# A change to a kernel

A Trainium2 kernel in raw Bass. Each change is traced through the code before it is run; then its result is given, and at the end why.

## The inputs

From the reference program:

~~~python
D_MODEL = 1024
BATCH = 1
SEQ = 512
DEPTH = 2
DEC_BATCH = 8
DEC_SEQ = 8
PAST_LEN = 4096
PAGE_SIZE = 128
N_AB = (DEPTH + 1) // 2
N_C = DEPTH // 2
D_A = D_MODEL // 2
POOL_WINDOWS = (2, 4, 8, 16)
N_POOL_GROUPS = len(POOL_WINDOWS)
POOL_GROUP = D_A // N_POOL_GROUPS
POOL_BUF = max(POOL_WINDOWS) - 1
D_B = D_MODEL // 2
CONV_K = 31
CONV_BUF = CONV_K - 1
D_C = D_MODEL
H_C = 8
CHUNK = 128
D_FF = 2816
FFN_K = 3
FFN_BUF = FFN_K - 1
EPS = 1e-6
kernel_name = "pool_conv_sgu_hybrid_step"
_drawn_inputs = setup_inputs
def setup_inputs(seed: int = 0) -> dict:
    key = jax.random.key(seed)
    ks = jax.random.split(key, 32)
    f32 = jnp.float32
    def nrm(k, shape, scale):
        return jax.random.normal(k, shape, f32) * scale
    return {
        "x_prompt": nrm(ks[0], (BATCH, SEQ, D_MODEL), 1.0),
        "x_sample": nrm(ks[1], (DEC_BATCH, DEC_SEQ, D_MODEL), 1.0),
        "state_pool": nrm(ks[2], (N_AB, DEC_BATCH, POOL_BUF, D_A), 1.0),
        "state_conv": nrm(ks[3], (N_AB, DEC_BATCH, CONV_BUF, D_B), 0.5),
        "state_ffn": nrm(ks[4], (DEPTH, DEC_BATCH, FFN_BUF, 2 * D_FF), 1.0),
        "mix_norm": 1.0 + nrm(ks[5], (DEPTH, D_MODEL), 0.02),
        "w_in_ab": nrm(ks[6], (N_AB, D_MODEL, D_A + 2 * D_B), D_MODEL ** -0.5),
        "pool_w": nrm(ks[7], (N_AB, N_POOL_GROUPS, POOL_GROUP, POOL_GROUP), POOL_GROUP ** -0.5),
        "pool_scale": 0.5 + nrm(ks[8], (N_AB, D_A), 0.05),
        "conv_w": nrm(ks[9], (N_AB, CONV_K, D_B), CONV_K ** -0.5),
        "conv_b": nrm(ks[10], (N_AB, D_B), 0.02),
        "conv_norm_g": 1.0 + nrm(ks[11], (N_AB, D_B), 0.02),
        "conv_norm_b": nrm(ks[12], (N_AB, D_B), 0.02),
        "w_out_ab": nrm(ks[13], (N_AB, D_A + D_B, D_MODEL), (D_A + D_B) ** -0.5),
        "w_in_c": nrm(ks[14], (N_C, D_MODEL, 2 * D_C), D_MODEL ** -0.5),
        "sgu_norm_g": 1.0 + nrm(ks[15], (N_C, D_C), 0.02),
        "sgu_norm_b": nrm(ks[16], (N_C, D_C), 0.02),
        "sgu_w": nrm(ks[17], (N_C, H_C, CHUNK, CHUNK), 0.5 * CHUNK ** -0.5),
        "sgu_bias": 1.0 + nrm(ks[18], (N_C, H_C, CHUNK), 0.1),
        "w_out_c": nrm(ks[19], (N_C, D_C, D_MODEL), D_C ** -0.5),
        "ffn_norm": 1.0 + nrm(ks[20], (DEPTH, D_MODEL), 0.02),
        "w_up": nrm(ks[21], (DEPTH, D_MODEL, 2 * D_FF), D_MODEL ** -0.5),
        "ffn_conv_w": nrm(ks[22], (DEPTH, FFN_K, 2 * D_FF), FFN_K ** -0.5),
        "ffn_conv_b": nrm(ks[23], (DEPTH, 2 * D_FF), 0.02),
        "w_down": nrm(ks[24], (DEPTH, D_FF, D_MODEL), D_FF ** -0.5),
        "final_norm": 1.0 + nrm(ks[25], (D_MODEL,), 0.02),
    }
def setup_inputs(seed=0):
    import zlib
    import numpy as np
    out = dict(_drawn_inputs(seed))
    spreads = {}
    factors = {'conv_b': 3.019,
     'conv_norm_g': 5.11,
     'conv_norm_b': 6.106,
     'sgu_norm_g': 23.207,
     'sgu_norm_b': 23.243,
     'ffn_conv_b': 3.2,
     'final_norm': 22.058,
     'pool_scale': 4.872,
     'ffn_norm': 2.768,
     'sgu_bias': 3.212}
    for name, (base, spread) in spreads.items():
        noise = np.random.default_rng([zlib.crc32(name.encode()), seed]).standard_normal(out[name].shape)
        drawn = base * np.exp(spread * noise) if base else spread * noise
        out[name] = __import__('jax').numpy.asarray(drawn.astype(out[name].dtype))
    for name, factor in factors.items():
        out[name] = (out[name] * factor).astype(out[name].dtype)
    return out
~~~

## The kernel

This version passes the check below. Parts that the changes do not touch are left out, as marked.

~~~python
from contextlib import ExitStack
import concourse.bass as bass
from concourse import mybir
F32 = mybir.dt.float32
F32R = mybir.dt.float32r
ALU = mybir.AluOpType
ACT = mybir.ActivationFunctionType
P = 128
PSUM_BANK = 512
WINDOWS = (2, 4, 8, 16)
def hybrid_trunk(nc, x, params, w_in_ab, pool_w, w_out_ab, w_in_c, w_out_c, w_up, w_down, gate_w, gate_bias,
                 gate_w_samples, pool_state, conv_state, ffn_state, state_pool, state_conv, y_prompt, y_sample,
                 pool_prompt, pool_old, pool_new, conv_prompt, conv_old, conv_new, sgu_v_prompt, sgu_v_sample,
                 ffn_rows):
    _, PR, D = y_prompt.shape
    NS, DS, _ = y_sample.shape
    SM = NS * DS
    T = PR + SM
    HALF = T // 2
    KD = D // P
    DH = D // 2
    KH = DH // P
    KF = w_down.shape[3] // P
    GROUPS = ((0, 8), (8, 8), (16, KF - 16))
    PB = state_pool.shape[2]
    CB = state_conv.shape[2]
    TAPS = CB + 1
    PE_TAPS = 10
    V_TAPS = TAPS - PE_TAPS
    FB = ffn_state.shape[3] // NS
    FK = FB + 1
    CH = PR // P
    EPS = 1e-6
    RT = CH + 1
# ... lines 35 to 39 left out
    AT = {pk: n for n, pk in enumerate(ORDER)}
    BANK = (0, 1, 2, 3, 0, 2, 4, 5, 6, 7, 0, 2, 4, 5, 1, 6, 7, 0, 2, 3, 4, 5, 1, 7, 6, 4, 2, 3)
    HALF_OF = [n % 8 for n in range(24)] + [4, 5, 6, 7]
# ... lines 43 to 66 left out
    RAW = {}
    RAW_SLOT, RAW_COUNT, RAW_FREES = [], [], []
    def raw_tile(slot, frees, unit=None):
# ... lines 70 to 76 left out
    for layer in range(2):
# ... lines 78 to 91 left out
    for c, u in enumerate(PAIR_UNIT):
# ... lines 93 to 96 left out
    def tiles_of(u):
        if U_OUT0 <= u < U_FFN0:
            return KH
        for f in U_FFN:
            for b, (_, n), fast in zip(U_GROUP, GROUPS, FAST):
                if not fast and f + b + 2 * n <= u < f + b + 2 * n + KD:
                    return n
        return KD
# ... lines 105 to 110 stand in the diff
        PC[name] = at
        at += n
    NP0 = PC["conv_w"]
    NPAR = at
    GL = CB + PR + NS * (CB + DS)
    XL = PB + PR + NS * (PB + DS)
    UL = FB + PR + NS * (FB + DS)
    BK = T - HALF + NS * FB
    HB = PR - HALF
    yp_rows = y_prompt.rearrange("b (r p) d -> p (b r) d", p=P)
    ys_rows = y_sample.rearrange("s t d -> (s t) d")
    with ExitStack() as ctx:
        def sb(name, shape, dt=F32):
            return ctx.enter_context(nc.sbuf_tensor(name, shape, dt))
        def sem(name):
            return ctx.enter_context(nc.semaphore(name))
        ctx.enter_context(nc.allow_non_contiguous_dma(reason="small state rows"))
        X = sb("residual", [P, KD, T])
        xh = sb("x_hi", [P, KD, T], F32R)
        xl = sb("x_lo", [P, KD, T], F32R)
        w_raw = [sb(f"w_raw{s}", [P, KD * P]) for s in range(2)]
        w_hi = [sb(f"w_hi{s}", [P, KD * P], F32R) for s in range(4)]
        w_lo = [sb(f"w_lo{s}", [P, KD * P], F32R) for s in range(4)]
        par = sb("params", [P, NPAR])
        state_T = sb("ffn_state_T", [P, 2, 2 * KF, NS * FB])
        ident = sb("ident", [P, P])
        ones = sb("ones", [P, P])
        rstd = sb("rstd", [P, T])
        sq = sb("squares", [P, 2, T])
        sqacc = sb("squares_sum", [P, T])
        poolw = sb("pool_w_sb", [P, KH, P])
        eps = sb("eps", [P, 1])
        table = sb("table", [P, 8])
        std = sb("std", [P, RT])
        rinv = sb("rinv", [P, RT])
# ... lines 146 to 148 left out
        at = -(-nc.sbuf_base // 32) * 32
# ... lines 150 to 153 left out
        hh, hl = placed("h_hi", 0, KD, T), placed("h_lo", KD * T, KD, T)
# ... lines 155 to 178 left out
        new_x = sqacc[:, 0:KH * SM].rearrange("p (a b) -> p a b", a=KH)
        new_glu = sqacc[:, KH * SM:2 * KH * SM].rearrange("p (a b) -> p a b", a=KH)
# ... lines 181 to 184 left out
        stash = cut(F1, (FB + NS * FB), 2 * KF)
        F2 = F1 + (FB + NS * FB) * 2 * KF
        back_raw = cut(F2, KD // 2, HALF)
        F3 = F2 + KD // 2 * HALF
        raw_more = cut(F3, 2, KD * P)
        F4 = F3 + 2 * KD * P
# ... lines 191 to 196 stand in the diff
            at = up[:, j, k:k + 1]
            return bass.AP(at.tensor, at.offset, [[HIDDEN + ARENA, P], [HALF, 2], [1, BK]])
        V = cut(0, KD, T)
        U = cut(KD * T, KD, T)
        v_rows = [cut(F3 + i * RT * P, RT, P) for i in range(2)]
        rstd_v = cut(F3 + 2 * RT * P, T)
        gate_w_T = cut(F4, KD, P)
        gate_b = cut(F4 + KD * P, KD, P)
        block_w = cut(F2, KD, SM)[0:SM]
        PS = ctx.enter_context(nc.psum_tensor("psum", [P, 8, PSUM_BANK], F32))
        acc = lambda slot: PS[:, 2 * slot:2 * slot + 2, 0:HALF]
        S0, S1, M0, M1 = 4, 5, 6, 7
# ... lines 209 to 213 left out
        raws = [w_raw[0][:, :], w_raw[1][:, :], raw_more[:, 0, :], raw_more[:, 1, :]]
# ... lines 215 to 218 left out
        raw_ready = [sem(f"raw_ready{q}") for q in range(4)]
        hi_ready, lo_ready, unit_done, acc_free = sem("w_hi_ready"), sem("w_lo_ready"), sem("unit_done"), sem("acc_free")
# ... lines 221 to 223 left out
        sq_ready, sq_added = sem("sq_ready"), sem("sq_added")
        var_mm, std_ready, rinv_ready, diag_ready = sem("var_mm"), sem("std_ready"), sem("rinv_ready"), sem("diag_ready")
        bc_mm, rstd_ready = sem("bc_mm"), sem("rstd_ready")
# ... lines 227 to 231 left out
        wx_ready, win_step, d_ready = sem("window_x_ready"), sem("win_step"), sem("d_ready")
        pool_scale_ready = sem("pool_scale_ready")
        pool_mm, hh_ready, h_lo_ready = sem("pool_mm"), sem("hh_ready"), sem("h_lo_ready")
        ya_read, ya_hi, ya_ready = sem("ya_read"), sem("ya_hi"), sem("ya_ready")
        mean_mm, cent_ready = sem("mean_mm"), sem("cent_ready")
        csq_ready, csq_added = sem("csq_ready"), sem("csq_added")
        cn_ready, cs_ready = sem("cn_ready"), sem("cs_ready")
        st_out = sem("st_out")
        tap0_ready, tap1_ready, tap_ready = sem("tap0_ready"), sem("tap1_ready"), sem("tap_ready")
        blk_hi, blk_sum, blk_step, blk_ready = sem("block_hi"), sem("block_sum"), sem("block_step"), sem("block_ready")
        w_sum_pool, w_sum = sem("w_sum_pool"), sem("w_sum")
        p1_ready, m_step = sem("p1_ready"), sem("m_step")
        silu_ready, h_ready, pad_ready, stash_ready = sem("silu_ready"), sem("h_ready"), sem("pad_ready"), sem("stash_ready")
        st_ffn, gw_ready = sem("st_ffn"), sem("gate_w_ready")
        vsum = sem("vsum")
        vsq_ready, vsq_added = sem("vsq_ready"), sem("vsq_added")
# ... lines 248 to 254 stand in the diff
        def pcol(name, i):
            if isinstance(i, int):
                return par[:, PC[name] + i:PC[name] + i + 1]
            return par[:, bass.ds(i + PC[name], 1)]
        @block.sync
        def _(sp):
            def load(r, src):
                slot = RAW_SLOT[r]
                earlier = [q for q in range(r) if RAW_SLOT[q] == slot]
                if earlier:
                    sp.wait_ge(lo_ready, RAW_FREES[earlier[-1]])
                sp.dma_start(raws[slot][:, 0:src.shape[1]], src).then_inc(raw_ready[slot], 16)
            for k in range(KD):
                sp.dma_start(X[:, k, :], x[:, k, :]).then_inc(ld_x[k], 16)
# ... lines 269 to 283 left out
            for layer in range(2):
# ... lines 285 to 289 left out
                for (t0, n), rb in zip(GROUPS, R_GROUP):
                    r0 = R_FFN[layer] + rb
                    for t in range(2 * n):
                        if rb == 0 and t == 2 and layer == 0:
                            sp.wait_ge(conv_whole, KH)
                            sp.wait_ge(conv_samples, KH)
                            sp.wait_ge(st_out, 16 * 4)
                        if rb == 0 and t == 2 and layer == 1:
                            sp.wait_ge(vn_ready, KD)
                            sp.wait_ge(z_mm, KD)
                            sp.wait_ge(st_v[0], 16 * KD)
                            sp.wait_ge(st_v[1], 16 * KD)
# ... lines 302 to 313 stand in the diff
            sp.wait_ge(st_v[0], 16 * KD)
            sp.wait_ge(st_v[1], 16 * KD)
            sp.wait_ge(st_y, 16 * RT)
        @block.tensor
        def _(pe):
            def products(q, k, r_at, nk, rh, rl, first, final, slot=None, lo=None):
                for n, (w, r) in enumerate(((w_hi, rh), (w_hi, rl), (w_lo, rh))):
                    if n == 2 and lo is not None:
                        pe.wait_ge(lo_ready, lo + 1)
                    for half in range(2):
                        last = nc.tensor.matmul(PS[:, 2 * (q % 2 if slot is None else slot) + half, 0:HALF], w[q][:, k * P:(k + 1) * P],
# ... lines 325 to 327 left out
            def weights(u, free=None):
                pe.wait_ge(lo_ready, u + 1)
# ... lines 330 to 333 left out
            def unit(q, u, nk, rh, rl, ready=None, base=0, middle=None, r0=0, order=None, free=None):
                weights(u, free)
                order = order or range(nk)
                for at, k in enumerate(order):
                    if ready is not None:
                        pe.wait_ge(ready, base + at + 1)
                    last = products(q, k, r0 + k, nk, rh, rl, at == 0, at == nk - 1)
                    if middle is not None and at == nk // 2:
                        middle()
                last.then_inc(unit_done, 1)
            def two_units(u, nk, rh, rl, ready, base):
                for q in range(2):
                    weights(u + q)
                    for k in range(nk - 1):
                        if q == 0:
                            pe.wait_ge(ready, base + k + 1)
                        products((u + q) % 4, k, k, nk, rh, rl, k == 0, False)
# ... lines 351 to 361 stand in the diff
                pe.wait_ge(diag_ready, r + 1)
                nc.tensor.matmul(PS[:, M0, 0:PR], ones[:, :], diag[:, 0:CH, :], start=True, stop=True)
                nc.tensor.matmul(PS[:, M1, 0:SM], ones[:, :], diag[:, CH, P - SM:P], start=True, stop=True)\
                    .then_inc(bc_mm, 1)
            def norm_sums(n, r, bank=S0, at=0):
                pe.wait_ge(sq_added, (KD - 1) * (n + 1))
                if n == 0:
                    pe.wait_ge(const_ready, 1)
                row_sums(sqacc, bank=bank, at=at).then_inc(var_mm, 1)
            def first_products(q, k):
                if k == 0:
                    pe.wait_ge(hi_ready, q + 1)
                pe.wait_ge(xl_ready, k + 1)
                last = products(q, k, k, KD, xh, xl, k == 0, k == KD - 1, lo=q if k == 0 else None)
                if k == KD - 1:
                    last.then_inc(unit_done, 1)
            def third_unit():
                pe.wait_ge(lo_ready, U_IN0 + 3)
                for k in range(KD):
# ... lines 381 to 384 left out
                    last = products(2, k, k, KD, xh, xl, k == 0, k == KD - 1, 2)
# ... lines 386 to 393 left out
            def conv_taps(c):
# ... lines 395 to 399 left out
                for n in range(PE_TAPS):
                    k = V_TAPS + n
                    pe.wait_ge(tap_w_ready, PE_TAPS * c + n + 1)
                    last = nc.tensor.matmul(PS[:, S0, 0:PR], tap_w[:, n, :], glu[:, c, k:k + PR],
# ... lines 404 to 416 left out
            def conv_mean(c):
                for half in range(2):
                    last = nc.tensor.matmul(PS[:, M0 + half, 0:HALF], ones[:, :],
# ... lines 420 to 446 left out
            for c in range(KH):
                last = conv_mean(c)
# ... lines 449 to 466 left out
            def block_products(ud, nk, blocks):
                half_of_hidden = {1: B11, 5: T1, 2: B21, 3: B22, 6: T2, 7: T3, 4: T4}
                for n, (p, kind) in enumerate(ORDER):
# ... lines 470 to 481 left out
                    for k in range(nk):
                        if block not in (B11, T1):
                            pe.wait_ge(blk_ready, blocks + 2 * nk + 5 * k + block - 1)
                        for a, (ws, rs) in enumerate(((w_hi, bh), (w_hi, bl), (w_lo, bh))):
                            last = nc.tensor.matmul(PS[:, BANK[n], 0:HALF], ws[w][:, cols + k * P:cols + (k + 1) * P],
# ... lines 487 to 489 left out
            def ffn(layer):
                n = 2 * layer + 1
                r = (2, 5)[layer]
                for g, ((t0, nt), ub) in enumerate(zip(GROUPS, U_GROUP)):
                    u0 = U_FFN[layer] + ub
                    ud = u0 + 2 * nt
                    if g == 0:
                        unit(0, u0, KD, xh, xl, xl_ready, KD * n)
                        norm_sums(n, r)
                        def middle():
# ... lines 500 to 502 left out
                        unit(1, u0 + 1, KD, xh, xl, middle=middle)
                    else:
                        unit(0, u0, KD, xh, xl, free=u0 - MS + FREED_AT[AT[3, 5]] + 1)
                        unit(1, u0 + 1, KD, xh, xl)
                    unit(2, u0 + 2, KD, xh, xl)
                    unit(3, u0 + 3, KD, xh, xl)
                    plain_units(u0 + 4, KD, xh, xl, 2 * nt - 4)
# ... lines 510 to 528 stand in the diff
            def middle1():
                spread(3)
            unit(1, U_IN1 + 1, KD, xh, xl, middle=middle1)
            unit(2, U_IN1 + 2, KD, xh, xl)
            unit(3, U_IN1 + 3, KD, xh, xl)
            plain_units(U_IN1 + 4, KD, xh, xl, KD - 4)
            def v_turn(m):
# ... lines 536 to 542 left out
                nc.tensor.transpose(PS[0:SM, M1, 0:P], V[:, m, PR:T], ident[:, :]).then_inc(v_T, 1)
# ... lines 544 to 555 left out
            def v_mean():
                pe.wait_ge(vsum, KD - 1)
                for half in range(2):
                    last = nc.tensor.matmul(PS[:, S0 + half, 0:HALF], ones[:, :],
# ... lines 560 to 571 left out
            unit(0, uu, KD, xh, xl, middle=v_mean)
            unit(1, uu + 1, KD, xh, xl)
            unit(2, uu + 2, KD, xh, xl, middle=v_var)
            spread(4)
            for m in range(3, KD):
                unit(m % 4, uu + m, KD, xh, xl, middle=lambda: turn_and_gate(2 * (m - 3)))
                if m < KD - 1:
                    turn_and_gate(2 * (m - 3) + 1)
            two_units(U_OUT1, KD, hh, hl, h_lo_ready, H_MIX[1])
            unit(2, U_OUT1 + 2, KD, hh, hl)
            unit(3, U_OUT1 + 3, KD, hh, hl)
            plain_units(U_OUT1 + 4, KD, hh, hl, KD - 4)
# ... lines 584 to 597 stand in the diff
            def split_n(u, done=None):
                if u >= N_UNITS:
                    return
                slot, nk, raw = u % 4, tiles_of(u), RAW[u]
                act.wait_ge(raw_ready[RAW_SLOT[raw]], RAW_COUNT[raw] * 16)
                if u >= 4:
                    act.wait_ge(unit_done, u - 3 if done is None else done)
                nc.scalar.activation(w_hi[slot][:, 0:nk * P], raws[RAW_SLOT[raw]][:, 0:nk * P], ACT.Copy).then_inc(hi_ready, 1)
            def norm_in(n, m, r, gname, gi):
                gain_hi(n, m, gname, gi)
                square(n, m, r)
            def gain_hi(n, m, gname, gi):
                act.wait_ge(*((ld_x[m], 16) if n == 0 else (acc_free, X_FINAL[n] + m + 1)))
                nc.scalar.activation(xh[:, m, :], X[:, m, :], ACT.Identity, bias=0.0,
                                     scale=pcol(gname, gi)).then_inc(xh_ready, 1)
            def square(n, m, r):
                if m == 0:
                    if r:
                        act.wait_ge(var_mm, r)
                        act.wait_ge(bc_mm, r)
                    if n == 1:
                        act.wait_ge(st_out, 16 * 4)
                elif m >= 3:
                    act.wait_ge(sq_added, (KD - 1) * n + m - 2)
                if n == 0 and m == 0:
                    nc.scalar.activation(PS[:, M0:M1 + 1, 0:HALF], halves(X[:, m, :]), ACT.Square).then_inc(sq_ready, 1)
                    return
                dst = sqacc[:, :] if m == 0 else sq[:, m % 2, :]
                nc.scalar.activation(dst, X[:, m, :], ACT.Square).then_inc(sq_ready, 1)
            def root(r, width, bank=S0, at=0):
                act.wait_ge(var_mm, r + 1)
                nc.scalar.activation(std[:, :], PS[:, bank, at:at + RT], ACT.Sqrt, bias=eps[:, 0:1],
                                     scale=1.0 / width).then_inc(std_ready, 1)
# ... lines 631 to 647 left out
            for c in range(KH):
                last = nc.scalar.activation(smp(xa[:, c, PB + PR:XL], PB + DS)[:, :, 0:PB], smp(pool_rows[:, c, :], PB),
# ... lines 650 to 652 left out
            for c in range(KH):
                last = nc.scalar.activation(smp(glu[:, c, CB + PR:GL], CB + DS)[:, :, 0:CB], smp(conv_rows[:, c, :], CB),
# ... lines 655 to 660 left out
            def diagonals(c):
# ... lines 662 to 666 left out
                for n in range(PE_TAPS):
                    nc.scalar.activation(tap_w[:, n, :], ident[:, :], ACT.Copy,
                                         scale=pcol("conv_w", (TAPS - PE_TAPS + n) * KH + c)).then_inc(tap_w_ready, 1)
# ... lines 670 to 785 left out
            def ffn(layer):
                n = 2 * layer + 1
                r = (2, 5)[layer]
                for g, ((t0, nt), ub) in enumerate(zip(GROUPS, U_GROUP)):
# ... lines 790 to 828 left out
                    for i in range(nt):
                        for j in range(2):
# ... lines 831 to 842 left out
                            nc.scalar.activation(conv_acc(j), window(j, 0), ACT.Identity,
                                                 bias=pcol("ffn_conv_b", ti + layer * 2 * KF),
                                                 scale=pcol("ffn_conv_w", ti + layer * FK * 2 * KF)).then_inc(tap0_ready, 1)
# ... lines 846 to 848 left out
                    if FAST[g]:
# ... lines 850 to 852 left out
                        def second_copy():
                            act.wait_ge(tap_ready, (nt + c0) * 2)
                            copy_p1(ud, 1)
                        blocks_hi(nt - 1, second_copy)
                        for m in range(8, MS):
                            if m in (AT[2, 1] + 8, AT[3, 1] + 4):
                                copy_p1(ud, 2 if m < 24 else 3)
                            block_hi(layer, g, m)
                        for q, m in enumerate((18, 20, 26)):
                            split_n(ud + MS + q, ud + m)
# ... lines 863 to 873 stand in the diff
                                act.dma_start(block_w, gate_w_samples).then_inc(ld_gw, 16)
# ... lines 875 to 895 stand in the diff
                if m == 0:
                    act.wait_ge(bc_mm, 4)
                    act.wait_ge(var_mm, 4)
                elif m >= 3:
                    act.wait_ge(vsq_added, m - 2)
                dst = sqacc[:, :] if m == 0 else sq[:, m % 2, :]
                nc.scalar.activation(dst, V[:, m, :], ACT.Square).then_inc(vsq_ready, 1)
            split_n(U_IN1 + 3)
            root(3, D)
            take_rstd(3, rstd)
            split_n(U_IN1 + 4)
            for m in range(2, KD):
                split_n(U_IN1 + m + 3)
            def v_affine(m):
                act.wait_ge(vn_ready, m + 1)
                nc.scalar.activation(V[:, m, :], V[:, m, :], ACT.Identity, bias=pcol("sgu_norm_b", m),
                                     scale=pcol("sgu_norm_g", m)).then_inc(va_ready, 1)
# ... lines 913 to 943 left out
            for m in range(1, KD):
                if m % 2:
                    split_n(uu + 7 + m // 2)
# ... lines 947 to 949 left out
            uz_hi(KD - 2)
            uz_hi(KD - 1)
            for m in range(KD):
# ... lines 953 to 967 stand in the diff
            pool.wait_ge(const_ready, 1)
            nc.gpsimd.affine_select(out=ident[:, :], in_=ones[:, :], compare_op=ALU.is_equal, fill=0.0, base=0,
                                    pattern=[[-1, P]], channel_multiplier=1).then_inc(ident_ready, 1)
            nc.gpsimd.memset(eps[:, :], EPS).then_inc(const_ready, 1)
            at = 0
            for w in WINDOWS:
                for j in range(w - 1):
                    nc.gpsimd.memset(corr[:, at:at + 1], w / (j + 1)).then_inc(corr_ready, 1)
                    at += 1
            def split_n(u):
                if u >= N_UNITS:
                    return
                slot, nk = u % 4, tiles_of(u)
                pool.wait_ge(hi_ready, u + 1)
                nc.gpsimd.tensor_tensor(w_lo[slot][:, 0:nk * P], raws[RAW_SLOT[RAW[u]]][:, 0:nk * P],
                                        w_hi[slot][:, 0:nk * P].bitcast(F32), ALU.subtract).then_inc(lo_ready, 1)
# ... lines 984 to 988 left out
            def windows(n):
# ... lines 990 to 997 left out
                src, lo, width = xa[:, g, :], 0, 1
                for level in range(g + 1):
# ... lines 1000 to 1005 left out
                    src, width = dst, 2 * width
# ... lines 1007 to 1051 left out
            def block_sum(layer, g, p, kind):
# ... lines 1053 to 1057 left out
                first, second = raws[RAW_SLOT[r]], raws[RAW_SLOT[r + 1]]
# ... lines 1059 to 1075 left out
            def ffn(layer):
                for g, ((t0, nt), ub) in enumerate(zip(GROUPS, U_GROUP)):
# ... lines 1078 to 1097 left out
                    for i in range(nt):
                        for j in range(2):
# ... lines 1100 to 1109 left out
                            pool.wait_ge(acc_free, u + 1)
                            dst = stash[:, :, ti]
                            nc.gpsimd.tensor_copy(dst[:, 0:FB], up[:, j, PR:PR + FB]).then_inc(stash_ready, 1)
                            nc.gpsimd.tensor_copy(dst[:, FB:].rearrange("p (s r) -> p s r", r=FB),
                                                  smp(up[:, j, FB + PR:UL], FB + DS)[:, :, DS:DS + FB]).then_inc(stash_ready, 1)
                    if FAST[g]:
                        for m in range(5, MS):
                            block_lo(layer, g, m)
                            if m == AT[0, 7]:
                                block_sum(layer, g, 1, 6)
# ... lines 1120 to 1127 stand in the diff
                if m == 2:
                    pool.wait_ge(ld_gw, 32)
                    nc.gpsimd.affine_select(out=gate_w_T, in_=gate_w_T, compare_op=ALU.is_ge, fill=0.0, base=0,
                                            pattern=[[0, KD], [1, P]], channel_multiplier=-1).then_inc(gw_ready, 1)
                    nc.gpsimd.affine_select(out=block_w, in_=block_w, compare_op=ALU.is_ge, fill=0.0, base=0,
                                            pattern=[[0, KD], [1, SM]], channel_multiplier=-1).then_inc(gw_ready, 1)
                if m == 1:
                    pool.wait_ge(acc_free, U_IN1 + 2)
                    pool.wait_ge(bc_mm, 4)
                    nc.gpsimd.tensor_tensor(sq[:, 0, :], V[:, 0, :], V[:, 1, :], ALU.add).then_inc(vsum, 1)
                elif m > 1:
                    pool.wait_ge(acc_free, U_IN1 + m + 1)
                    pool.wait_ge(vsum, m - 1)
                    nc.gpsimd.tensor_tensor(sq[:, 0, :], sq[:, 0, :], V[:, m, :], ALU.add).then_inc(vsum, 1)
            uu = U_IN1 + KD
            for m in range(2 * KD):
                split_n(uu + m + 3)
            pool.wait_ge(xl_ready, 4 * KD)
            pool.wait_ge(st_v[0], 16 * KD)
            pool.wait_ge(st_v[1], 16 * KD)
            pool.wait_ge(z_mm, KD)
# ... lines 1149 to 1154 stand in the diff
                dve.wait_ge(xh_ready, KD * n + m + 1)
                nc.vector.scalar_tensor_tensor(out=xl[:, m, :], in0=X[:, m, :], scalar=pcol(gname, gi),
                                               in1=xh[:, m, :].bitcast(F32), op0=ALU.mult, op1=ALU.subtract)\
                    .then_inc(xl_ready, 1)
            def add_square(n, m):
                dve.wait_ge(sq_ready, KD * n + m + 1)
                if m > 1:
                    dve.wait_ge(sq_added, (KD - 1) * n + m - 1)
                nc.vector.tensor_tensor(sqacc[:, :], sqacc[:, :], sq[:, m % 2, :], ALU.add).then_inc(sq_added, 1)
            def residual(u, m):
                dve.wait_ge(unit_done, u + 1)
                nc.vector.tensor_tensor(halves(X[:, m, :]), acc(u % 2), halves(X[:, m, :]), ALU.add)\
                    .then_inc(acc_free, 1)
            def factors(r):
                dve.wait_ge(std_ready, r + 1)
                nc.vector.reciprocal(rinv[:, :], std[:, :]).then_inc(rinv_ready, 1)
                dve.wait_ge(rinv_ready, r + 1)
                if r < 6:
                    for t in range(RT):
                        last = nc.vector.tensor_scalar(diag[:, t, :], ident[:, :], rinv[:, t:t + 1], None, ALU.mult)
                    last.then_inc(diag_ready, 1)
# ... lines 1176 to 1366 left out
            def ffn(layer):
                n = 2 * layer + 1
                r = (2, 5)[layer]
                for g, ((t0, nt), ub) in enumerate(zip(GROUPS, U_GROUP)):
# ... lines 1371 to 1483 left out
                    if FAST[g]:
# ... lines 1485 to 1517 left out
                        take_p3(3)
                        take_p6(3)
                        take_p7(3)
# ... lines 1521 to 1532 stand in the diff
            dve.wait_ge(rstd_ready, 4)
            for m in range(KD):
                scaled(U_IN1 + m, V[:, m, :])
# ... lines 1536 to 1538 left out
            def v_norm(m):
                nc.vector.tensor_tensor(V[:, m, :], V[:, m, :], rstd_v[:, :], ALU.mult).then_inc(vn_ready, 1)
            def z_bias(m):
                dve.wait_ge(z_mm, m + 1)
                nc.vector.tensor_tensor(V[:, m, 0:PR].rearrange("p (c i) -> p c i", c=CH),
                                        PS[:, S0, :].rearrange("p (c i) -> p c i", c=CH),
                                        gate_b[:, m:m + 1, :].to_broadcast([P, CH, P]), ALU.add).then_inc(zb_ready, 1)
                nc.vector.tensor_tensor(smp(V[:, m, PR:T]), smp(PS[:, S1, 0:SM]),
                                        gate_b[:, m:m + 1, 0:DS].to_broadcast([P, NS, DS]), ALU.add).then_inc(zb_ready, 1)
# ... lines 1548 to 1592 left out
            uz_lo(KD - 1)
            for m in range(KD):
                residual(U_OUT1 + m, m)
                x_lo(3, m, "ffn_norm", KD + m)
# ... lines 1597 to 1611 stand in the diff
            ("ffn_conv_w", 2 * FK * 2 * KF), ("ffn_conv_b", 2 * 2 * KF)]
def kernel(**inputs):
    import numpy as np
# ... lines 1615 to 1677 left out
    rows = o["ffn_rows"].transpose(0, 2, 3, 1).reshape(2, 1 + ns, fb, 2 * kf * P)
# ... lines 1679 to 1681 left out
~~~

## The check

Each version is built for the chip and then run in the instruction-level simulator with its race detector on. The run must end, and the outputs must be finite and agree with the reference within bounds. A version can fail by a data race, a semaphore race, a deadlock, NaN or inf, wrong values, a read of memory that it has not written, or a refusal by the build. The simulator fills memory that was never written with NaN and refuses most reads of bytes that still belong to an earlier tile.

## Change 1, to the kernel above

~~~diff
--- before.py
+++ after.py
@@ -105,6 +105,7 @@
     H_MIX = (0, KH + GROUPS[-1][1])
     H_FFN = (KH, KH + GROUPS[-1][1] + KD)
     X_FINAL = (None, U_OUT0 + KD, U_IN1 - KD, U_OUT1, N_UNITS - KD)
+    LAST = (((P * 2, T), range(2, RT)), ((0, P * 2), range(2)))
     PC = {}
     at = 0
     for name, n in param_tiles(KD, KH, KF, TAPS, FK):
@@ -191,6 +192,9 @@
         w_sums = cut(F4, 4, KD // 2 * P)
         p1_copy = [up[:, q, FB:FB + HALF] for q in range(2)]
         u2 = back_raw[:, 0, :]
+        KL = GROUPS[-1][1] * P
+        last_hi, last_lo = ([w[m][:, :] for m in range(4)]
+                            + [v[:, :, :].rearrange("p k t -> p (k t)")[:, m * KL:(m + 1) * KL] for m in range(4)] for w, v in ((w_hi, xh), (w_lo, xl)))
         xg = cut(0, 2, T)
         y_rows = cut(2 * T, RT, D)
         def window(j, k):
@@ -248,7 +252,7 @@
         vn_ready, va_ready, v_T = sem("vn_ready"), sem("va_ready"), sem("v_T")
         vrow_ready, st_v, z_mm, zb_ready = sem("vrow_ready"), [sem("st_v0"), sem("st_v1")], sem("z_mm"), sem("zb_ready")
         uz_ready = sem("uz_ready")
-        y_row_done = sem("y_row_done")
+        y_row_done, y_left, y_right = sem("y_row_done"), sem("y_left"), sem("y_right")
         xg_ready, y_T, yrow_ready, y_scaled, st_y = sem("xg_ready"), sem("y_T"), sem("yrow_ready"), sem("y_scaled"), sem("st_y")
         st_state = sem("st_state")
         block = ctx.enter_context(nc.Block())
@@ -302,12 +306,14 @@
                         load(r0 + t, w_up[layer, 2 * t0 + t])
                     for m in range(KD):
                         load(r0 + 2 * n + m, w_down[layer, m, :, t0 * P:(t0 + n) * P])
-            for n, r in enumerate((0, 2, CH)):
+            for n, r in enumerate(LAST[0][1]):
                 sp.wait_ge(y_row_done, n + 1)
                 if r < CH:
                     sp.dma_start(yp_rows[:, r, :], y_rows[:, r, :]).then_inc(st_y, 16)
                 else:
                     sp.dma_start(ys_rows, y_rows[P - SM:P, CH, :]).then_inc(st_y, 16)
+            sp.wait_ge(y_scaled, 2)
+            sp.dma_start(yp_rows[:, 0, :], y_rows[:, 0, :]).then_inc(st_y, 16)
             sp.wait_ge(st_state, 16 * 2)
             sp.wait_ge(st_out, 16 * 4)
             sp.wait_ge(st_ffn, 16 * 2)
@@ -351,11 +357,11 @@
                 pe.wait_ge(ready, base + nk)
                 for q in range(2):
                     products((u + q) % 4, nk - 1, nk - 1, nk, rh, rl, False, True).then_inc(unit_done, 1)
-            def row_sums(src, first=True, final=True, bank=S0, at=0):
-                for r in range(RT):
+            def row_sums(src, first=True, final=True, bank=S0, at=0, rows=range(RT)):
+                for r in rows:
                     lo = r * P if r < CH else T - P
                     last = nc.tensor.matmul(PS[:, bank, at + r:at + r + 1], src[:, lo:lo + P], ones[:, 0:1],
-                                            start=(first and r == 0), stop=(final and r == RT - 1),
+                                            start=(first and r == rows[0]), stop=(final and r == rows[-1]),
                                             skip_group_check=True)
                 return last
             def spread(r):
@@ -510,19 +516,20 @@
                     if FAST[g]:
                         block_products(ud, nt // 2, (layer * sum(FAST) + g) * 7 * KD // 2)
                         continue
-                    two_units(ud, nt, hh, hl, h_lo_ready, H_FFN[layer])
                     if layer == 0:
+                        two_units(ud, nt, hh, hl, h_lo_ready, H_FFN[layer])
                         unit(2, ud + 2, nt, hh, hl)
                         unit(3, ud + 3, nt, hh, hl)
                         for q in range(4):
                             unit(q, ud + 4 + q, nt, hh, hl)
-            def out_rows(j, m):
-                pe.wait_ge(xg_ready, m + 1)
-                if not isinstance(m, int) or m:
-                    pe.wait_ge(yrow_ready, m * 2)
-                for r in range(CH):
-                    nc.tensor.transpose(PS[:, M0, r * P:(r + 1) * P], xg[:, j, r * P:(r + 1) * P], ident[:, :])
-                nc.tensor.transpose(PS[:, M1, 0:P], xg[:, j, T - P:T], ident[:, :]).then_inc(y_T, 1)
+            def out_rows(n):
+                pe.wait_ge(xg_ready, n + 1)
+                if n >= 2:
+                    pe.wait_ge(yrow_ready, n - 1)
+                for a, r in enumerate(LAST[n // KD][1]):
+                    lo = r * P if r < CH else T - P
+                    last = nc.tensor.transpose(PS[:, M0 + n % 2, a * P:(a + 1) * P], xg[:, n % 2, lo:lo + P], ident[:, :])
+                last.then_inc(y_T, 1)
             ffn(0)
             unit(0, U_IN1, KD, xh, xl, xl_ready, KD * 2)
             norm_sums(2, 3)
@@ -584,14 +591,40 @@
             ffn(1)
             ud = N_UNITS - KD
             nt = GROUPS[-1][1]
-            for m in range(2, KD):
-                unit(m % 4, ud + m, nt, hh, hl, middle=lambda: out_rows(m % 2, m - 2))
-            out_rows(0, KD - 2)
-            pe.wait_ge(sq_added, (KD - 1) * 4 + KD - 2)
-            row_sums(sqacc, final=False)
-            pe.wait_ge(sq_ready, KD * 5)
-            row_sums(sq[:, 1, :], first=False).then_inc(var_mm, 1)
-            out_rows(1, KD - 1)
+            def last_products(n, ks):
+                m, (lo, hi) = n % KD, LAST[n // KD][0]
+                for k in ks:
+                    for a, (ws, rs) in enumerate(((last_hi, hh), (last_hi, hl), (last_lo, hh))):
+                        last = nc.tensor.matmul(PS[:, n % 4, 0:hi - lo], ws[m][:, k * P:(k + 1) * P], rs[:, k, lo:hi],
+                                                start=(k == 0 and a == 0), stop=(k == nt - 1 and a == 2))
+                return last
+            for n in range(4):
+                pe.wait_ge(lo_ready, ud + n + 1)
+                pe.wait_ge(acc_free, ud - 1 + n // 2)
+                pe.wait_ge(h_lo_ready, H_FFN[1] + nt - 1)
+                last_products(n, range(nt - 1))
+            pe.wait_ge(h_lo_ready, H_FFN[1] + nt)
+            for n in range(4):
+                last_products(n, [nt - 1]).then_inc(unit_done, 1)
+            for n in range(4, 2 * KD):
+                if n < KD:
+                    pe.wait_ge(lo_ready, ud + n + 1)
+                pe.wait_ge(acc_free, ud + n - 3)
+                last_products(n, range(nt // 2))
+                for q in ((0, 1) if n == 4 else (2, 3) if n == 5 else (n - 2,)):
+                    out_rows(q)
+                if n == KD + 1:
+                    pe.wait_ge(sq_added, (KD - 1) * 4 + KD - 2)
+                    row_sums(sqacc, final=False, rows=LAST[0][1])
+                    pe.wait_ge(sq_ready, KD * 5)
+                    row_sums(sq[:, 1, :], first=False, rows=LAST[0][1]).then_inc(var_mm, 1)
+                last_products(n, range(nt // 2, nt)).then_inc(unit_done, 1)
+            out_rows(2 * KD - 2)
+            pe.wait_ge(sq_added, (KD - 1) * 4 + 2 * (KD - 2))
+            row_sums(sqacc, final=False, bank=S1, rows=LAST[1][1])
+            pe.wait_ge(sq_ready, KD * 6)
+            row_sums(sq[:, 1, :], first=False, bank=S1, rows=LAST[1][1]).then_inc(var_mm, 1)
+            out_rows(2 * KD - 1)
         @block.scalar
         def _(act):
             act.dma_start(par[:, 0:NP0], params[:, 0:NP0]).then_inc(ld_p0, 16)
@@ -863,11 +896,11 @@
                         continue
                     product_hi(nt - 1)
                     table_for(4 + layer, ACT.Sqrt)
-                    for m in range(KD):
+                    for m in range(0 if layer else KD):
                         split_n(ud + m + 3)
                         if m == 0:
-                            act.wait_ge(stash_ready, 2 * 2 * KF * (layer + 1))
-                            act.dma_start(ffn_rows[layer], stash).then_inc(st_ffn, 16)
+                            act.wait_ge(stash_ready, 2 * 2 * KF)
+                            act.dma_start(ffn_rows[0], stash).then_inc(st_ffn, 16)
                         if layer == 0:
                             if m == 4:
                                 act.dma_start(gate_w_T, gate_w).then_inc(ld_gw, 16)
@@ -875,21 +908,42 @@
                                 act.dma_start(gate_b.rearrange("p h i -> p (h i)"),
                                               gate_bias.to_broadcast([P, KD * P])).then_inc(ld_gb, 16)
                             norm_in(2, m, r + 1, "mix_norm", KD + m)
-                        else:
-                            if m >= 2:
-                                take_y(m - 2)
-                            act.wait_ge(acc_free, X_FINAL[4] + m + 1)
-                            square(4, m, r + 1)
-                            nc.scalar.activation(xg[:, m % 2, :], X[:, m, :], ACT.Identity, bias=0.0,
-                                                 scale=pcol("final_norm", m)).then_inc(xg_ready, 1)
-                if layer == 1:
-                    take_y(KD - 2)
-            def take_y(m):
-                act.wait_ge(y_T, m + 1)
-                nc.scalar.activation(y_rows[:, 0:CH, m * P:(m + 1) * P],
-                                     PS[:, M0, :].rearrange("p (r c) -> p r c", r=CH), ACT.Copy).then_inc(yrow_ready, 1)
-                nc.scalar.activation(y_rows[P - SM:P, CH, m * P:(m + 1) * P], PS[P - SM:P, M1, 0:P], ACT.Copy)\
-                    .then_inc(yrow_ready, 1)
+                    if layer == 1:
+                        last_stage(ud)
+            def last_split(ud, m):
+                r = RAW[ud + m]
+                act.wait_ge(raw_ready[RAW_SLOT[r]], RAW_COUNT[r] * 16)
+                act.wait_ge(unit_done, ud - 3 + m if m < 4 else ud)
+                nc.scalar.activation(last_hi[m][:, 0:KL], raws[RAW_SLOT[r]][:, 0:KL], ACT.Copy).then_inc(hi_ready, 1)
+            def last_stage(ud):
+                for n in range(2 * KD):
+                    for q in range(2 * n + 3, min(2 * n + 5, KD)):
+                        last_split(ud, q)
+                    if n == 0:
+                        act.wait_ge(stash_ready, 2 * 2 * KF * 2)
+                        act.dma_start(ffn_rows[1], stash).then_inc(st_ffn, 16)
+                    m, (lo, hi) = n % KD, LAST[n // KD][0]
+                    act.wait_ge(acc_free, ud + n + 1)
+                    if n == 0:
+                        act.wait_ge(var_mm, 6)
+                        act.wait_ge(bc_mm, 6)
+                    if m >= 3:
+                        act.wait_ge(sq_added, (KD - 1) * 4 + (n // KD) * (KD - 2) + m - 2)
+                    nc.scalar.activation(sqacc[:, lo:hi] if m == 0 else sq[:, m % 2, lo:hi], X[:, m, lo:hi],
+                                         ACT.Square).then_inc(sq_ready, 1)
+                    if n < 2 * KD - 1:
+                        if n >= 2:
+                            act.wait_ge(y_T, n - 1)
+                        nc.scalar.activation(xg[:, n % 2, lo:hi], X[:, m, lo:hi], ACT.Identity, bias=0.0,
+                                             scale=pcol("final_norm", m)).then_inc(xg_ready, 1)
+                    if n == KD + 1:
+                        last_root(0, S0)
+                last_root(1, S1)
+            def last_root(part, bank):
+                act.wait_ge(var_mm, 7 + part)
+                a, b = LAST[part][1][0], LAST[part][1][-1] + 1
+                nc.scalar.activation(std[:, a:b], PS[:, bank, a:b], ACT.Sqrt, bias=eps[:, 0:1], scale=1.0 / D)\
+                    .then_inc(std_ready, 1)
             ffn(0)
             def v_square(m):
                 act.wait_ge(cent_ready, KH + m + 1)
@@ -953,15 +1007,14 @@
                 split_n(U_OUT1 + m + 3)
                 norm_in(3, m, 5, "ffn_norm", KD + m)
             ffn(1)
-            root(6, D)
-            take_y(KD - 1)
-            act.wait_ge(rinv_ready, 7)
-            act.wait_ge(yrow_ready, 2 * KD)
-            for r in (1, 3):
-                nc.scalar.activation(y_rows[:, r, :], y_rows[:, r, :], ACT.Copy, scale=rinv[:, r:r + 1])\
-                    .then_inc(y_scaled, 1)
-                act.wait_ge(y_scaled, (r + 1) // 2)
-                act.dma_start(yp_rows[:, r, :], y_rows[:, r, :]).then_inc(st_y, 16)
+            act.wait_ge(rinv_ready, 8)
+            act.wait_ge(yrow_ready, 2 * KD - 1)
+            nc.scalar.activation(y_rows[:, 1, 0:D // 2], y_rows[:, 1, 0:D // 2], ACT.Copy, scale=rinv[:, 1:2])\
+                .then_inc(y_left, 1)
+            act.wait_ge(y_left, 1)
+            act.wait_ge(y_row_done, 4)
+            act.wait_ge(y_right, 1)
+            act.dma_start(yp_rows[:, 1, :], y_rows[:, 1, :]).then_inc(st_y, 16)
         @block.gpsimd
         def _(pool):
             nc.gpsimd.memset(ones[:, :], 1.0).then_inc(const_ready, 1)
@@ -1120,8 +1173,14 @@
                         for q in range(3):
                             split_n(ud + MS + q)
                         continue
-                    for m in range(KD):
-                        split_n(ud + m + 3)
+                    for m in range(3, KD + (0 if layer else 3)):
+                        if layer == 0:
+                            split_n(ud + m)
+                            continue
+                        r = RAW[ud + m]
+                        pool.wait_ge(hi_ready, ud + m + 1)
+                        nc.gpsimd.tensor_tensor(last_lo[m][:, 0:KL], raws[RAW_SLOT[r]][:, 0:KL],
+                                                last_hi[m][:, 0:KL].bitcast(F32), ALU.subtract).then_inc(lo_ready, 1)
             ffn(0)
             for m in range(KD):
                 split_n(U_IN1 + m + 3)
@@ -1149,6 +1208,15 @@
             pool.wait_ge(zb_ready, 2 * KD)
             nc.gpsimd.memset(up[:, :, 0:FB], 0.0).then_inc(pads_zero, 1)
             ffn(1)
+            pool.wait_ge(rinv_ready, 7)
+            pool.wait_ge(yrow_ready, KD)
+            for r in LAST[0][1]:
+                rows = y_rows[:, r, :]
+                nc.gpsimd.tensor_scalar(rows, rows, rinv[:, r:r + 1], None, ALU.mult).then_inc(y_row_done, 1)
+            pool.wait_ge(rinv_ready, 8)
+            pool.wait_ge(yrow_ready, 2 * KD - 1)
+            rows = y_rows[:, 1, D // 2:D - P]
+            nc.gpsimd.tensor_scalar(rows, rows, rinv[:, 1:2], None, ALU.mult).then_inc(y_right, 1)
         @block.vector
         def _(dve):
             def x_lo(n, m, gname, gi):
@@ -1521,12 +1589,63 @@
                         take_p4(3)
                         continue
                     product_lo(nt - 1)
+                    if layer:
+                        last_stage(ud)
+                        continue
                     for m in range(KD):
                         residual(ud + m, m)
-                        if layer == 0:
-                            x_lo(2, m, "mix_norm", KD + m)
-                        if 0 < m < KD - layer:
-                            add_square(2 * layer + 2, m)
+                        x_lo(2, m, "mix_norm", KD + m)
+                        if m:
+                            add_square(2, m)
+            def last_stage(ud):
+                def last_residual(n):
+                    m, (lo, hi) = n % KD, LAST[n // KD][0]
+                    dve.wait_ge(unit_done, ud + n + 1)
+                    nc.vector.tensor_tensor(X[:, m, lo:hi], PS[:, n % 4, 0:hi - lo], X[:, m, lo:hi], ALU.add)\
+                        .then_inc(acc_free, 1)
+                def last_square(n):
+                    m, (lo, hi) = n % KD, LAST[n // KD][0]
+                    dve.wait_ge(sq_ready, KD * 4 + n + 1)
+                    if m > 1:
+                        dve.wait_ge(sq_added, (KD - 1) * 4 + (n // KD) * (KD - 2) + m - 1)
+                    nc.vector.tensor_tensor(sqacc[:, lo:hi], sqacc[:, lo:hi], sq[:, m % 2, lo:hi], ALU.add)\
+                        .then_inc(sq_added, 1)
+                def take_rows(n):
+                    m, rows = n % KD, LAST[n // KD][1]
+                    dve.wait_ge(y_T, n + 1)
+                    nc.vector.tensor_copy(y_rows[:, rows[0]:rows[-1] + 1, m * P:(m + 1) * P],
+                                          PS[:, M0 + n % 2, 0:len(rows) * P].rearrange("p (r c) -> p r c", c=P))\
+                        .then_inc(yrow_ready, 1)
+                def last_factors(part):
+                    a, b = LAST[part][1][0], LAST[part][1][-1] + 1
+                    dve.wait_ge(std_ready, 7 + part)
+                    nc.vector.reciprocal(rinv[:, a:b], std[:, a:b]).then_inc(rinv_ready, 1)
+                for n in range(2 * KD - 1):
+                    last_residual(n)
+                    for q in (() if n < 4 else (0, 1) if n == 4 else (2, 3) if n == 5 else (n - 2,)):
+                        take_rows(q)
+                    if n % KD not in (0, KD - 1):
+                        last_square(n)
+                    if n == KD + 2:
+                        last_factors(0)
+                n = 2 * KD - 1
+                take_rows(n - 2)
+                last_residual(n)
+                lo, hi = LAST[1][0]
+                dve.wait_ge(acc_free, ud + n + 1)
+                dve.wait_ge(y_T, n - 1)
+                nc.vector.tensor_scalar(xg[:, 1, lo:hi], X[:, KD - 1, lo:hi], pcol("final_norm", KD - 1), None, ALU.mult)\
+                    .then_inc(xg_ready, 1)
+                take_rows(n - 1)
+                last_factors(1)
+                dve.wait_ge(rinv_ready, 8)
+                dve.wait_ge(y_T, n + 1)
+                for r in range(2):
+                    nc.vector.tensor_scalar(y_rows[:, r, D - P:D], PS[:, M1, r * P:(r + 1) * P], rinv[:, r:r + 1], None,
+                                            ALU.mult).then_inc(y_row_done if r else y_scaled, 1)
+                dve.wait_ge(yrow_ready, 2 * KD - 1)
+                nc.vector.tensor_scalar(y_rows[:, 0, 0:D - P], y_rows[:, 0, 0:D - P], rinv[:, 0:1], None, ALU.mult)\
+                    .then_inc(y_scaled, 1)
             ffn(0)
             dve.wait_ge(st_ffn, 16)
             factors(3)
@@ -1597,15 +1716,6 @@
                 if m:
                     add_square(3, m)
             ffn(1)
-            factors(6)
-            dve.wait_ge(yrow_ready, 2 * KD)
-            for n, r in enumerate((0, 2, CH)):
-                if r < CH:
-                    rows = y_rows[:, r, :]
-                    nc.vector.tensor_scalar(rows, rows, rinv[:, r:r + 1], None, ALU.mult).then_inc(y_row_done, 1)
-                else:
-                    rows = y_rows[P - SM:P, CH, :]
-                    nc.vector.tensor_scalar(rows, rows, rinv[P - SM:P, CH:CH + 1], None, ALU.mult).then_inc(y_row_done, 1)
 def param_tiles(KD, KH, KF, TAPS, FK):
     return [("mix_norm", 2 * KD), ("ffn_norm", 2 * KD), ("final_norm", KD), ("pool_scale", KH), ("conv_b", KH),
             ("conv_norm_g", KH), ("conv_norm_b", KH), ("sgu_norm_g", KD), ("sgu_norm_b", KD), ("conv_w", TAPS * KH),
~~~

### Trace

**Step 1. The diff in order.**
- `LAST`: with PR=512, SM=64, T=576, CH=4, RT=5, KD=8 it is ((256,576), rows 2..4) and ((0,256), rows 0..1).
- `last_hi`/`last_lo`: 8 weight slots each, four in w_hi/w_lo and four in xh/xl. KL = 6·128 = 768.
- Semaphores `y_left`, `y_right` are added.
- sync: prompt rows 2 and 3 and the sample row wait on `y_row_done` 1..3; row 0 waits on `y_scaled` 2.
- tensor: `row_sums(rows)`, `out_rows(n)` on banks 6 and 7, `last_products` on banks 0..3, 16 half-width units, and sums in S0 and S1.
- scalar: `last_split`, `last_stage`, `last_root`, left half of row 1.
- gpsimd: low splits for m=3..7, scaling of rows 2..4, part of row 1.
- vector: `last_stage` with residuals, squares, row copies, factors and the final xg tile; the old tail is removed.

**Step 2. Weight slots.** Does xh/xl hold four slots, and is it free? Each has 8·576 = 4608 columns and the slots end at 3072. `last_split` for m≥4 waits `unit_done, ud`, so every up unit reading xh/xl is done. For m=3 the wait is ud, which covers unit ud-1, the last reader of w_hi[3]. The splits are 3,4 at n=0, 5,6 at n=1 and 7 at n=2, and gpsimd's `range(3, KD)` matches them. Layer 0's `range(3, KD+3)` repeats the old ud+3..ud+10. Each low write waits `hi_ready, ud+m+1`. Nothing overwrites the slots before the second pass, n=8..15.

**Step 3. Banks 0..3.** The old accumulator of unit ud-2 holds banks 0,1 and that of ud-1 holds 2,3. Waits `acc_free, ud - 1 + n // 2` give ud-1 for n=0,1 and ud for n=2,3, which free the right pair. At n=4 the wait is ud+1, residual 0, same bank 0; at n=15 it is ud+12, residual 11, bank 3. Widths 320 and 256 fit 512 fp32 columns. Each group has its own bank, so one `start` cannot clear another group's bits, the hazard the Trainium skill's PSUM page describes.

**Step 4. Sums.** sq_added starts at 28 and sq_ready at 32. The vector engine adds n=1..6 (to 34) and n=9..14 (to 40). PE at n=9 waits 34 and sq_ready 40; after the loop, 40 and 48. These agree. sq[1] at n=9 is rewritten only in columns 0:256, while PE reads 256:576 for part 0. S0 takes columns 2..4 and S1 columns 0..1. var_mm goes 7, 8; std_ready 7, 8; rinv_ready 7, 8. The counts close.

**Step 5. Deadlock?** At n=2 scalar waits y_T 1, from `out_rows(0)` in PE's n=4, which needs lo_ready ud+5 (split at scalar's n=0) and acc_free ud+1. Vector at n=3 waits sq_ready 36, which scalar reaches after that y_T. At n=5 `out_rows(2)` needs xg_ready 3 and yrow_ready 1; the latter comes from `take_rows(0)` at vector's n=4, after unit_done ud+5. A middle trip, n=9: scalar's `last_root(0, S0)` waits var_mm 7, which PE issues midway through n=9 needing only xg_ready 8, yrow_ready 6, sq_added 34 and sq_ready 40, all from n≤7. At the end, PE's `out_rows(14)` needs yrow 13 (vector's n=14), and `out_rows(15)` needs yrow 14 and xg_ready 16. No cycle appears.

**Step 6. xg at its end.** xg_ready is incremented by scalar for n=0..14, and then by vector once: `nc.vector.tensor_scalar(xg[:, 1, lo:hi], ...).then_inc(xg_ready, 1)`. PE waits `xg_ready, n + 1`, so 15 for tile 14. Is vector's increment ordered after scalar's fifteenth? Vector waits unit_done ud+16, acc_free ud+16 and y_T 14. y_T 14 is `out_rows(13)`, which needs xg_ready 14. unit_done ud+16 follows from PE's n=15, which also needs no more than xg_ready 14. From scalar, `last_square(14)` needs sq_ready 47, the square at n=14, but that activation is issued before the xg write of n=14. So nothing on vector waits for scalar's xg write of n=14. The value 15 can be reached by 14 scalar increments plus vector's, and `out_rows(14)` would then read xg[0] before its write. Scalar normally gets there sooner, since vector has an add, a copy and a residual in between, but that is timing and not order.

**Step 7. y_row_done.** The same question for the row semaphore. gpsimd increments it three times, in `for r in LAST[0][1]`, after rinv_ready 7 and yrow_ready 8. Vector increments it once: `.then_inc(y_row_done if r else y_scaled, 1)`, for r=1. sync waits `y_row_done, n + 1` with n=0,1,2. Does vector wait for gpsimd's rows anywhere after ffn(1)? Its waits are unit_done, y_T, sq_ready, sq_added, acc_free, std_ready, rinv_ready and yrow_ready. None of these carries an increment that gpsimd makes after its row scaling; gpsimd's own increments there go to y_row_done and y_right, which only sync and scalar read. So after two gpsimd increments, vector's can complete the 3, and sync would start `ys_rows` from `y_rows[P - SM:P, CH, :]` before or while gpsimd scales row 4. This wait can be met by different increments; gpsimd and vector are independent engines.

**Step 8. The other semaphores of the tail.** Does the fault spread? scalar's wait `y_row_done, 4` needs all four and is sound. y_scaled has only vector's two increments, in queue order, and sync waits 2. y_left belongs to scalar and y_right to gpsimd. st_y gets four DMAs from sync and one from scalar, with a single wait at 16·5, so no partial value is read. yrow_ready is vector's alone and reaches 15, the value `2 * KD - 1`.

**Step 9. Values and legality.** Row 1 is covered by scalar 0:512, gpsimd 512:896 and vector 896:1024; row 0 by vector in 0:896 and 896:1024. Rows 2..4 are scaled whole after yrow_ready 8. Transposes of rows 2..4 start at 256, 384 and 448, inside the written xg columns. gpsimd touches only SBUF here, and each vector instruction has one PSUM input. The arithmetic gives the right result on the usual schedule. The arena offsets of `up` and `stash` are in left-out lines; the xg and y_rows views themselves are unchanged.

**Step 10. Weighing.** Weights, banks, sums and progress all hold. Two shared counters do not: xg_ready at 15 (scalar and vector) and y_row_done at 1, 2 and 3 (gpsimd and vector). Both have intermediate waits that unordered increments from two engines can satisfy. The data accesses behind them would race as a consequence, but the ambiguous wait comes first. On ordinary timing the values would come out right, so the forecast rests on the detector judging order and not observed times: a semaphore race is expected.

Verdict before the run: it fails with a semaphore race (chance of passing: 22 in 100).

### Result

The version failed with a semaphore race.

~~~text
SemaphoreRace: DVE (I-14327) increments semaphore 196:xg_ready from 15 to 16 and is not ordered after PE (I-8191)'s wait for it >= 15, which can be met by Activation (I-10221) (incremented it to 15) and also by this update: on hardware the wait may pass after either.
~~~

## Trying a fix

Step 6 found this. DVE (I-14327) is the vector engine's one increment of xg_ready, printed as 15 to 16; PE (I-8191) is the wait for 15 in `out_rows(14)`, and Activation (I-10221) is scalar's fifteenth. Step 7's slip on y_row_done is mended too.

~~~diff
--- before.py
+++ after.py
@@ -254,4 +254,5 @@
         uz_ready = sem("uz_ready")
         y_row_done, y_left, y_right = sem("y_row_done"), sem("y_left"), sem("y_right")
+        xg_last = sem("xg_last")
         xg_ready, y_T, yrow_ready, y_scaled, st_y = sem("xg_ready"), sem("y_T"), sem("yrow_ready"), sem("y_scaled"), sem("st_y")
         st_state = sem("st_state")
@@ -524,5 +525,5 @@
                             unit(q, ud + 4 + q, nt, hh, hl)
             def out_rows(n):
-                pe.wait_ge(xg_ready, n + 1)
+                pe.wait_ge(*((xg_ready, n + 1) if n < 2 * KD - 1 else (xg_last, 1)))
                 if n >= 2:
                     pe.wait_ge(yrow_ready, n - 1)
@@ -1013,6 +1014,5 @@
                 .then_inc(y_left, 1)
             act.wait_ge(y_left, 1)
-            act.wait_ge(y_row_done, 4)
-            act.wait_ge(y_right, 1)
+            act.wait_ge(y_right, 2)
             act.dma_start(yp_rows[:, 1, :], y_rows[:, 1, :]).then_inc(st_y, 16)
         @block.gpsimd
@@ -1636,5 +1636,5 @@
                 dve.wait_ge(y_T, n - 1)
                 nc.vector.tensor_scalar(xg[:, 1, lo:hi], X[:, KD - 1, lo:hi], pcol("final_norm", KD - 1), None, ALU.mult)\
-                    .then_inc(xg_ready, 1)
+                    .then_inc(xg_last, 1)
                 take_rows(n - 1)
                 last_factors(1)
@@ -1643,5 +1643,5 @@
                 for r in range(2):
                     nc.vector.tensor_scalar(y_rows[:, r, D - P:D], PS[:, M1, r * P:(r + 1) * P], rinv[:, r:r + 1], None,
-                                            ALU.mult).then_inc(y_row_done if r else y_scaled, 1)
+                                            ALU.mult).then_inc(y_right if r else y_scaled, 1)
                 dve.wait_ge(yrow_ready, 2 * KD - 1)
                 nc.vector.tensor_scalar(y_rows[:, 0, 0:D - P], y_rows[:, 0, 0:D - P], rinv[:, 0:1], None, ALU.mult)\
~~~

Scalar alone now raises xg_ready to 15, and vector's tile 15 has `xg_last`. gpsimd alone raises y_row_done to 3. y_right gets one increment from gpsimd and one from vector, and its only wait asks for both, so no partial count can be mistaken. The patch adds one semaphore and no wait that could close a cycle. What remains is a data race or wrong value in the tail that the first stop hid, which seems the smaller chance. Chance of passing: 85 in 100.

The patched version passed the check.

The pass confirms that the reported wait is now unambiguous and that nothing else stopped the check; the patched version was not run on a chip. The patch cures the fault: `xg_last` and `y_right` take vector's increments, and no work is moved or made to wait longer. The `y_right` hunks passed only together with the `xg_last` hunks, so no run tested them alone, though step 7 supports them. The printed lines show no further place to mend.

## Why change 1 failed

The rule: where every increment of the semaphore is 1, as here, a wait for a count proves a particular write only if every increment that it does not count is ordered after the wait or after the increments that it counts. Vector's last-tile increment was ordered after neither.

The Trainium skill's overview says the engines run in parallel and synchronise only through semaphores, so a run on a chip could give a wrong result. If vector came first, PE would transpose `xg[:, 0, 0:256]` still holding tile 12 (not run; unlikely in time). Before change 1, only scalar incremented `xg_ready` in the printed lines.

The trace in hindsight. The forecast of a semaphore race was right. Step 6 decided it and named the reported wait. The counts of steps 3 to 5 agree on a recount: sq_added 28, 34, 40; sq_ready 40 and 48; acc_free ud+12 at n=15. Step 5's "needing only" leaves out PE's wait for acc_free ud+6 at n=9; residual 5 meets it, so its conclusion stands. Step 9's "one PSUM input" should read at most one, since `last_square` and `last_factors` read only SBUF. The result shows that the detector judges order, not the observed timing. The second fault, on `y_row_done` (step 7), was not reported, since the run stopped at the first. The code supports it, and the patched version removes it by moving vector's increment to `y_right`, whose only wait asks for both increments. Step 9's arena remark touched left-out lines, and the verdict did not rest on it.

To carry over. When a change lets a second engine increment a counted semaphore, and every increment of it is 1, check for each wait on it that every increment which the wait does not count is ordered after the wait or after the increments that it counts; otherwise the count no longer says which write has finished.
